# A change to a kernel

A Trainium2 kernel in raw Bass. Each change is traced through the code before it is run; then its result is given, and at the end why.

## The inputs

From the reference program:

~~~python
D_MODEL = 1024
BATCH = 1
SEQ = 1024
DEPTH = 1
MIX_WIDTH = D_MODEL
RWKV_WIDTH = MIX_WIDTH // 2
RWKV_HEAD_DIM = 64
RWKV_HEADS = RWKV_WIDTH // RWKV_HEAD_DIM
RWKV_DECAY_LORA = 64
RWKV_AAA_LORA = 64
RWKV_GATE_LORA = 128
RWKV_GN_EPS = 64e-5
GLA_WIDTH = MIX_WIDTH - RWKV_WIDTH
GLA_HEADS = 4
GLA_DV = GLA_WIDTH // GLA_HEADS
GLA_DK = GLA_DV // 2
GLA_KEY_WIDTH = GLA_HEADS * GLA_DK
GLA_GATE_LORA = 16
GLA_GATE_TEMP = 16.0
GLA_CHUNK = 64
CONV_WIDTH = 3
PLE_DIM = 256
D_FF = -(-8 * D_MODEL // (3 * 256)) * 256
NORM_EPS = 1e-6
RWKV_SPLITS = (RWKV_WIDTH, 2 * RWKV_WIDTH, 3 * RWKV_WIDTH,
               3 * RWKV_WIDTH + 2 * RWKV_DECAY_LORA,
               3 * RWKV_WIDTH + 2 * RWKV_DECAY_LORA + RWKV_AAA_LORA)
RWKV_IN_WIDTH = RWKV_SPLITS[-1] + RWKV_GATE_LORA
GLA_SPLITS = (2 * GLA_KEY_WIDTH + GLA_WIDTH, 2 * GLA_KEY_WIDTH + 2 * GLA_WIDTH)
GLA_IN_WIDTH = GLA_SPLITS[-1] + 2 * GLA_GATE_LORA
IN_WIDTH = RWKV_IN_WIDTH + GLA_IN_WIDTH
GRID_W = 64
def setup_inputs(seed=0):
    out = dict(first_inputs(seed))
    for name, value in second_inputs(seed + 1).items():
        if name != "x":
            out[name + "_2"] = value
    return out
def setup_inputs(seed=0):
    import zlib
    import numpy as np
    out = dict(_drawn_inputs(seed))
    spreads = {}
    factors = {'rwkv_ln_b': 5.857,
     'gla_a_up': 3.0,
     'ple_gate_b': 8.0,
     'ctx_2': 6.264,
     'c_ctx_2': 3.003,
     'b_ada_2': 3.407,
     'norm1_g_2': 8.0,
     'norm2_g_2': 22.074,
     'dw_bias_2': 36.919,
     'conv_ln_g_2': 51.803,
     'conv_ln_b_2': 47.371,
     'rpb_2': 25.1,
     'final_g_2': 21.769}
    for name, (base, spread) in spreads.items():
        noise = np.random.default_rng([zlib.crc32(name.encode()), seed]).standard_normal(out[name].shape)
        drawn = base * np.exp(spread * noise) if base else spread * noise
        out[name] = __import__('jax').numpy.asarray(drawn.astype(out[name].dtype))
    for name, factor in factors.items():
        out[name] = (out[name] * factor).astype(out[name].dtype)
    return out
~~~

## The kernel

This version passes the check below. Parts that the changes do not touch are left out, as marked.

~~~python
import math
from contextlib import ExitStack
import numpy as np
import concourse.bass as bass
from concourse import mybir
F32 = mybir.dt.float32
F32R = mybir.dt.float32r
ALU = mybir.AluOpType
ACTF = mybir.ActivationFunctionType
AX = mybir.AxisListType
PART = 128
TOK = 1024
# ... lines 13 to 15 left out
CH = 64
# ... lines 17 to 37 left out
def constants():
# ... lines 39 to 82 left out
    hb = (t[:, None] // CH) == (t[None, :] // CH)
    c["head_ones"] = hb.astype(f)
# ... lines 85 to 99 left out
class Count:
    real = False
    def __init__(self, nc, name, step):
        self.sem, self.step, self.n, self.at = nc.alloc_semaphore(name), step, 0, {}
    def one(self, *name):
        self.n += 1
        if name:
            self.at[name] = self.n
        return self.sem, self.step
# ... lines 109 to 121 left out
    def wait_ge(self, *marks):
        for counter, n in marks:
            if counter.real and n > self.seen.get(counter, 0):
                self.seen[counter] = n
                self.e.wait_ge(counter.sem, n * counter.step)
# ... lines 127 to 154 left out
class Kernel:
# ... lines 156 to 254 left out
    def plan_block1(self):
# ... lines 256 to 330 left out
        self.XT, self.S = ([sb(n, [PART, LANES, CH]) for k in range(2)] for n in ("s_XT", "s_S"))
# ... lines 332 to 336 left out
        self.AR, self.MM = ([sb(n, [PART, LANES, 2, CH]) for k in range(3)] for n in ("s_AR", "s_MM"))
# ... lines 338 to 355 left out
        self.H = put(64, "H", rows)
# ... lines 357 to 672 left out
        after = {(j, 1): (lambda t=j - 2: decays(t)) for j in range(2, 6)}
        after[0, 1] = lambda: self.over_pe("x", NBLK, self.x_w[0][:].rearrange("p a b -> p (a b)"))
# ... lines 675 to 803 left out
    def gla_scan_pe(self):
# ... lines 805 to 814 left out
        for u in range(-2, NSUB):
# ... lines 816 to 822 left out
            if u >= 0:
                Qs, S, P, KeT, chunk = self.g_Qs[u % 2], self.g_S[u % 2], self.g_P[u % 2], self.g_KeT[u % 2], self.gla_chunk(u)
# ... lines 825 to 827 left out
                for d in range(2):
                    pe.wait_ge(dve["g_P", u, d])
                    for l in range(2):
                        for h, H in enumerate(H01):
                            at = ps[:, 6 + h, PART * d + CH * l:PART * d + CH * (l + 1)]
                            pe.e.matmul(at, S[H, 2 * d + l, :], Qs[H, 2 * d + l, GLEV, :], start=True, stop=False)
# ... lines 834 to 915 left out
    def gla_scan_dve(self):
# ... lines 917 to 923 left out
        def scores(n, d):
            SM, P = self.g_SM[d], self.g_P[n % 2][:, L[d]]
# ... lines 926 to 933 left out
        for u in range(-2, NSUB):
# ... lines 935 to 946 left out
            if 0 <= u < NSUB - 1:
                S = self.g_S[(u + 1) % 2][:].rearrange("p (d l) v -> p d (l v)", d=2)
                dve.wait_ge(pe["g_oo", u], act["g_dec", u], act["g_o", min(u, NBLK - 1)])
                dve.e.tensor_tensor(S, S, ps[:, 6:8, 256:512], ALU.add).then_inc(*dve.one("g_S", u))
# ... lines 951 to 1073 left out
        blocks, after = self.rwkv_blocks(), {}
# ... lines 1075 to 1210 left out
                self.scaled_kk_dve(j - 11)
        self.scaled_keys_dve(3)
        self.scaled_kk_dve(3)
        self.ada_bias_dve(11)
        self.ada_gain_dve()
        dve.wait_ge(self.pe["mod_rows"])
        dve.e.tensor_copy(self.mod_rows[:], self.ps[0:DC, 5, :]).then_inc(*dve.one("mod_rows"))
        self.meet(dve, "rwkv_in")
    def rwkv_zero_pool(self):
        pool = self.pool
        pool.wait_ge(self.pe["r", 14])
        for x in (self.ZZ[0][:], self.ZZ[1][:], self.B[:, 0:4, :]):
            pool.e.memset(x, 0.0).then_inc(*pool.one())
    def blocks_there(self, eng, counter, n, ks):
        nd = self.dram["nd"]
        for k in ks:
            for d in range(2):
                eng.e.dma_start(self.N16[4 * k:4 * k + 4, d], nd[n % 2, 4 * d:4 * d + 4, 16 * k:16 * k + 16, 16 * (k % 4):16 * (k % 4) + 16]) \
                    .then_inc(*counter.one("in", n))
    def inverse_back(self, eng, counter, n, ks):
        zd = self.dram["zd"]
        if n >= 2:
            eng.wait_ge(self.pe["l4", n - 2, 1], self.dve["zz", n - 2, 1])
        for k in ks:
            eng.e.dma_start(self.ZZ[n % 2][16 * k:16 * k + 16, :, :, :, 16 * (k % 4):16 * (k % 4) + 16].rearrange("i x d w c -> i (x d w) c"),
                            zd[n % 2, k].rearrange("x d w i c -> i (x d w) c")).then_inc(*counter.one("in", n))
    def rwkv_scan_sp(self):
        sp, sg, pe, dve = self.sp, self.dram["sg"], self.pe, self.dve
        nd, zd = self.dram["nd"], self.dram["zd"]
        def sig(t):
            sp.wait_ge(pe["cum", t - 1, 1])
            sp.e.dma_start(self.sig[:], sg[:, t].rearrange("d p c -> p d c")).then_inc(*self.t_in.one("sig", t))
        sig(1)
        for n in range(NSUB):
            sp.wait_ge(dve["nm", n, 1])
            sp.e.dma_start(nd[n % 2].rearrange("l p c -> p l c"), self.NM[n % 3][:, :, 0, :]).then_inc(*self.t_n.one("out", n))
            if n:
                sp.wait_ge(self.t_z["out", n - 1], self.pool["zero"])
                self.inverse_back(sp, self.t_z, n - 1, range(0, 8, 2))
            sp.wait_ge(self.t_n["out", n])
            self.blocks_there(sp, self.t_n, n, range(0, 8, 2))
            if n % 2 and (n + 3) // 2 < NBLK:
                sig((n + 3) // 2)
            sp.wait_ge(dve["x16", n])
            sp.e.dma_start(zd[n % 2].rearrange("k x d w i c -> (k x) (d w i c)"), self.Z16[:].rearrange("p d w i c -> p (d w i c)")) \
                .then_inc(*self.t_z.one("out", n))
        sp.wait_ge(self.t_z["out", NSUB - 1])
        self.inverse_back(sp, self.t_z, NSUB - 1, range(0, 8, 2))
        self.meet(sp, "rwkv_scan")
    def hb(self, d, b, at=0):
        return self.ps[:, 4 * d + b, at:at + 256].rearrange("p (l t) -> p l t", t=CH)
    def fb(self, d, b):
        return self.ps[:, 4 * d + b, :].rearrange("p (l t) -> p l t", t=PART)
    def heads_pe(self, d, b, wide, at, terms, *name):
        pe = self.pe
        for x in range(4):
            for H in H01:
                for n, (lhsT, rhs) in enumerate(terms):
                    r, at_x = rhs(4 * d + x, H), x * wide + at
                    mm = pe.e.matmul(self.ps[H, 4 * d + b, at_x:at_x + r.shape[-1]], lhsT(4 * d + x, H), r, start=(n == 0), stop=(n == len(terms) - 1))
        mm.then_inc(*pe.one(*name))
    def cum_pe(self, t):
        pe = self.pe
        pe.wait_ge(self.t_in["sig", t])
        for d in range(2):
            for x in range(4):
                mm = pe.e.matmul(self.ps[:, 4 * d + 2 + x // 2, (x % 2) * 256:(x % 2) * 256 + 256], self.sig[:, d, blk(x)], self.tri[:, d, :],
                                 start=True, stop=True)
            mm.then_inc(*pe.one("cum", t, d))
    def rwkv_scan_pe(self):
        pe, act, dve, ps = self.pe, self.act, self.dve, self.ps
        for u in range(-2, NSUB):
            n, m = u + 2, u + 1
            if u >= 0:
                tok = [w[0] // CH for w in self.gla_where(u // 2, u % 2)]
                S, XT, AR, BKT, MM, NM = self.S[u % 2], self.XT[u % 2], self.AR[u % 3], self.BKT[u % 3], self.MM[u % 3], self.NM[u % 3]
                v = lambda l, H: self.VT[H, tok[l // 4], l % 4, :]
                for d in range(2):
                    pe.wait_ge(dve["scaled", u, d], self.pool["zero"])
                    if u % 2 and (u + 3) // 2 < NBLK:
# ... lines 1291 to 1296 stand in the diff
                for w, name in ((0, "gb"), (1, "gk")):
                    for d in range(2):
                        pe.wait_ge(dve["pr", n, d])
                        if u >= 0:
                            pe.wait_ge(dve["xt", u, d])
                        elif u == -1:
                            pe.wait_ge(act["BKT", 0, d])
                        self.heads_pe(d, w, PART, 0, ((lambda l, H: self.BK[H, l, w, :], lambda l, H: AR_n[H, l].rearrange("p a b -> p (a b)")),), name, n, d)
            if u >= 0:
                for d in range(2):
                    pe.wait_ge(act["Rn", u, d], dve["xt", u, d])
                    self.heads_pe(d, 2, CH, 256, ((lambda l, H: XT[H, l, :], lambda l, H: self.Rn[H, l, :]),), "uu", u, d)
            if u >= 0:
# ... lines 1310 to 1321 stand in the diff
                    pe.wait_ge(dve["nm", n, d])
                    for x in range(4):
                        for w in range(2):
                            for H in H01:
                                tr = pe.e.matmul(ps[H, 4 * d, x * PART + w * CH:x * PART + (w + 1) * CH], self.BK[H, 4 * d + x, w, :], self.eye[H, :],
                                                 start=True, stop=True)
                    tr.then_inc(*pe.one("tr", n, d))
            if 0 <= m < NSUB:
                NM_m, ZZ, ZZ2 = self.NM[m % 3], self.ZZ[m % 2], self.ZZ2
                pe.wait_ge(self.t_z["in", m], self.t_zb["in", m])
                for d in range(2):
                    if n < NSUB:
                        pe.wait_ge(act["BKT", n, d])
                    else:
                        pe.wait_ge(dve["xt", u, d])
                    self.heads_pe(d, 0, CH, 0, ((lambda l, H: NM_m[H, l, 0, :], lambda l, H: ZZ[H, l % 4, l // 4, 0, :]),), "p4", m, d)
            if 0 <= m < NSUB:
                for d in range(2):
                    pe.wait_ge(dve["t4", m, d])
                    if n < NSUB:
                        pe.wait_ge(dve["mm", n, d])
                    for x in range(4):
                        for H in H01:
                            pe.e.matmul(ps[H, 4 * d + 1, x * PART:x * PART + CH], ZZ[H, x, d, 1, :], self.T[H, 4 * d + x, :], start=True, stop=True)
                            mm = pe.e.matmul(ps[H, 4 * d + 1, x * PART + CH:(x + 1) * PART], self.T[H, 4 * d + x, :], ZZ[H, x, d, 1, :],
                                             start=True, stop=True)
                    mm.then_inc(*pe.one("l4", m, d))
            if u % 2 == 0 and (u + 4) // 2 < NBLK:
                if u >= 0:
                    pe.wait_ge(act["U", u, 1], dve["y", u, 1])
                else:
                    pe.wait_ge(act["Ei", 0, 1])
                self.cum_pe((u + 4) // 2)
            if 0 <= m < NSUB:
                for d in range(2):
                    pe.wait_ge(dve["zz", m, d])
                    self.heads_pe(d, 0, CH, 0, ((lambda l, H: NM_m[H, l, 0, :], lambda l, H: ZZ2[H, l, 0, :]),), "p5", m, d)
                for d in range(2):
                    pe.wait_ge(dve["t5", m, d])
                    self.heads_pe(d, 1, CH, 0, ((lambda l, H: self.T[H, l, :], lambda l, H: ZZ2[H, l, 1, :]),), "l5", m, d)
        self.meet(pe, "rwkv_scan")
    def exps_act(self, t):
        act, pe, dve, ps = self.act, self.pe, self.dve, self.ps
        L = [slice(0, 4), slice(4, 8)]
        for d in range(2):
            cum = ps[:, 4 * d + 2:4 * d + 4, :].rearrange("p b (l x t) -> p (b l) x t", l=2, x=2)
            act.wait_ge(pe["cum", t, d])
            if t:
                act.wait_ge(dve["pr", 2 * t - 1, d])
            act.e.activation(self.Ex[:, L[d]], cum[:, :, 1, :], ACTF.Exp).then_inc(*act.one())
            act.e.activation(self.En[:, L[d]], cum[:, :, 0, :], ACTF.Exp, scale=-1.0).then_inc(*act.one())
            act.e.activation(self.Ei[:, L[d]], cum[:, :, 0, :], ACTF.Exp).then_inc(*act.one("Ei", t, d))
    def rwkv_scan_act(self):
        pe, act, dve, ps = self.pe, self.act, self.dve, self.ps
        L = [slice(0, 4), slice(4, 8)]
        for u in range(-2, NSUB):
            if u >= 0:
                for d in range(2):
                    act.wait_ge(pe["rh", u, d])
                    act.e.activation(self.Rn[:, L[d]], self.hb(d, 2), ACTF.Copy, scale=-1.0).then_inc(*act.one("Rn", u, d))
                for d in range(2):
                    act.wait_ge(pe["uu", u, d])
                    act.e.activation(self.U[:, L[d]], self.hb(d, 2, 256), ACTF.Copy).then_inc(*act.one("U", u, d))
            if 0 <= u + 1 < NSUB:
                act.wait_ge(self.t_z["out", u + 1], self.pool["zero"])
                self.inverse_back(act, self.t_zb, u + 1, range(1, 8, 2))
            if u + 2 < NSUB:
                for d in range(2):
                    act.wait_ge(pe["tr", u + 2, d])
                    act.e.activation(self.BKT[(u + 2) % 3][:, L[d]].rearrange("p l w c -> p l (w c)"), self.fb(d, 0), ACTF.Copy) \
                        .then_inc(*act.one("BKT", u + 2, d))
                act.wait_ge(self.t_n["out", u + 2])
                self.blocks_there(act, self.t_nb, u + 2, range(1, 8, 2))
            if u % 2 == 0 and (u + 4) // 2 < NBLK:
                self.exps_act((u + 4) // 2)
        self.meet(act, "rwkv_scan")
    def rwkv_scan_pool(self):
        self.pool.e.memset(self.S[0][:], 0.0).then_inc(*self.pool.one("zero"))
        self.meet(self.pool, "rwkv_scan")
    def substitute_dve(self, n):
        dve = self.dve
        dve.wait_ge(self.t_n["in", n], self.t_nb["in", n])
        if n:
            dve.wait_ge(self.t_z["out", n - 1])
        dve.c.tensor_copy(self.Z16[:, :, 1], self.eye16[:]).then_inc(*dve.one())
        N, Z = self.N16[:, 0], self.Z16[:, 0, 1]
        def both(x, second, first, rest):
            return bass.AP(tensor=x.tensor, offset=x.offset + first, ap=[x.ap[0], [second - first, 2]] + rest)
        for s in range(15):
            p, q, k = 15 - s, s, 15 - s
            zn, nn = 512, 256
            part = self.tmp16[:, 0:2 * k * (s + 1)].rearrange("p (d i c) -> p d i c", d=2, i=k)
            rows = both(Z, zn + (q + 1) * 16, p, [[16, k], [1, s + 1]])
            pivot = both(Z, zn + q * 16, p * 16 + p, [[0, k], [1, s + 1]])
            col = both(N, nn + (q + 1) * 16 + q, p, [[16, k], [0, s + 1]])
            dve.c.tensor_tensor(part, col, pivot, ALU.mult).then_inc(*dve.one())
            dve.c.tensor_tensor(rows, rows, part, ALU.subtract).then_inc(*dve.one())
        dve.c.tensor_copy(self.Z16[:, :, 0], self.Z16[:, :, 1].rearrange("p d i c -> p d c i")).then_inc(*dve.one("x16", n))
    def rwkv_scan_dve(self):
        pe, act, dve, ps = self.pe, self.act, self.dve, self.ps
        L = [slice(0, 4), slice(4, 8)]
        rkv = self.rkv
        dve.e.memset(self.last[:], 1.0).then_inc(*dve.one())
        dve.wait_ge(self.t_misc["r_const"])
        for d in range(2):
            dve.at["scaled", 0, d] = dve.n
        def products(n):
            t, AR, F = n // 2, self.AR[n % 3], self.F[n % 3]
            where = self.gla_where(t, n % 2)
            for d in range(2):
                tok, s = where[d]
                tc, W = slice(s * CH, (s + 1) * CH), slice(tok, tok + CH)
                last = s * CH + (CH - 1 if d == 0 else 0)
                dve.wait_ge(act["Ei", t, d])
                if n >= 3:
                    dve.wait_ge(pe["yy", n - 3, d])
                if n:
                    dve.wait_ge(pe["tr", n - 1, d])
                dve.c.tensor_tensor(F[:, L[d]], self.last[:, L[d]], self.Ei[:, L[d], last:last + 1], ALU.mult).then_inc(*dve.one())
                dve.e.tensor_tensor(AR[:, L[d], 0], self.kk[:, :, W], self.Ex[:, L[d], tc], ALU.mult).then_inc(*dve.one())
                dve.e.tensor_tensor(self.BK[:, L[d], 0], self.bb[:, :, W], self.En[:, L[d], tc], ALU.mult).then_inc(*dve.one())
                dve.e.tensor_tensor(AR[:, L[d], 1], rkv[:, 0:4, W], self.Ei[:, L[d], tc], ALU.mult).then_inc(*dve.one())
                dve.e.tensor_tensor(self.BK[:, L[d], 1], rkv[:, 4:8, W], self.En[:, L[d], tc], ALU.mult).then_inc(*dve.one())
                dve.c.tensor_copy(self.last[:, L[d]], self.Ei[:, L[d], last:last + 1]).then_inc(*dve.one("pr", n, d))
        products(0)
        for u in range(-2, NSUB):
            n, m = u + 2, u + 1
            if u >= 0:
                S, Sn = self.S[u % 2], self.S[(u + 1) % 2]
                for d in range(2):
                    dve.wait_ge(pe["ss", u, d])
                    dve.e.tensor_tensor(Sn[:, L[d]], S[:, L[d]], self.hb(d, 3), ALU.add).then_inc(*dve.one("S", u, d))
            if n < NSUB:
                for w, to, name in ((0, self.NM[n % 3], "nm"), (1, self.MM[n % 3], "mm")):
                    for d in range(2):
                        dve.wait_ge(pe[("gb", "gk")[w], n, d])
                        dve.e.tensor_tensor(to[:, L[d]].rearrange("p l a b -> p l (a b)"), self.fb(d, w),
                                            rep(self.gram_mask[:, d].rearrange("p a b -> p (a b)"), 4), ALU.mult).then_inc(*dve.one(name, n, d))
            if u >= 0:
                for d in range(2):
# ... lines 1462 to 1471 stand in the diff
                for d in range(2):
                    dve.wait_ge(pe["p4", m, d])
                    dve.e.tensor_tensor(self.T[:, L[d]], self.hb(d, 0), rep(self.lev_mask[:, 0, d], 4), ALU.mult).then_inc(*dve.one("t4", m, d))
            if 0 <= m < NSUB:
                for d in range(2):
                    dve.wait_ge(pe["l4", m, d])
                    dve.e.tensor_tensor(self.ZZ2[:, L[d]], self.ZZ[m % 2][:, :, d],
                                        self.fb(d, 1).rearrange("p l (w c) -> p l w c", w=2), ALU.subtract).then_inc(*dve.one("zz", m, d))
                for d in range(2):
                    dve.wait_ge(pe["p5", m, d])
                    dve.e.tensor_tensor(self.T[:, L[d]], self.hb(d, 0), rep(self.lev_mask[:, 1, d], 4), ALU.mult).then_inc(*dve.one("t5", m, d))
                for d in range(2):
                    dve.wait_ge(pe["l5", m, d])
                    dve.e.tensor_tensor(self.XT[m % 2][:, L[d]], self.ZZ2[:, L[d], 1], self.hb(d, 1), ALU.subtract).then_inc(*dve.one("xt", m, d))
            if n < NSUB:
                self.substitute_dve(n)
        self.meet(dve, "rwkv_scan")
    def rwkv_out_sp(self):
        sp, i = self.sp, self.i
        for dst, src in ((self.r_hones[:], i["k_head_ones"]), (self.r_hsel2[:], i["k_head_sel"]), (self.r_gup[:], i["rwkv_g_up"][0]),
                         (self.r_sglo2[:], self.dram["lo"][2])):
            sp.e.dma_start(dst, src).then_inc(*self.t_misc.one("ro"))
        sp.e.dma_start(self.rkv[:, 8:12, :], self.dram["v"]).then_inc(*self.t_keep.one("v_back"))
        sp.e.dma_start(self.B[:, 4:8, :], self.dram["y_gla"]).then_inc(*self.t_in.one("y_gla_back"))
        self.chunks_sp("o", self.o_w, "w_out")
        self.meet(sp, "rwkv_out", self.t_misc["ro"], self.t_in["y_gla_back"])
    def chunks_sp(self, tag, dst, name, *free):
        self.sp.wait_ge(*free)
        for k in range(DC):
            self.sp.e.dma_start(dst[:, k, :], self.i[name][0][blk(k), :]).then_inc(*self.t_k[k].one(tag, k))
    def chunk_high_act(self, tag, high, x, k):
        self.act.wait_ge(self.t_k[k][tag, k])
        self.part_act(high[:, k, :], x[:, k, :], tag, "wh", k)
    def low_in_place(self, eng, low, x, high, *name):
        eng.e.tensor_tensor(low, x, high.bitcast(F32), ALU.subtract).then_inc(*eng.one(*name))
    def head_sum_pe(self, src, base, *name):
        pe = self.pe
        for h in range(2):
            mm = pe.e.matmul(self.ps[:, base + h, :], self.r_hones[:], src[:, half(h)], start=True, stop=True)
        mm.then_inc(*pe.one(*name))
    def rwkv_out_pe(self):
        pe, dve, act = self.pe, self.dve, self.act
        pe.wait_ge(self.t_misc["ro"])
        for c in range(5):
            if c < 4:
                if c:
                    pe.wait_ge(dve["ro_bv", c - 1])
                self.head_sum_pe(self.B[:, c, :], 0, "ro_mean", c)
                pe.wait_ge(dve["ro_y", c], dve["ro_rk", c])
                self.head_sum_pe(self.rkv[:, c, :], 0, "ro_bonus", c)
                pe.wait_ge(act["ro_sq", c])
                self.token_sums_pe(self.r_sq[c % 2][:], self.r_hsel2[:], 16 * c, NBLK, "ro_sums", c)
            if c:
                if c >= 2:
                    pe.wait_ge(dve["ro", c - 2])
                for h in range(2):
                    mm = pe.e.matmul(self.ps[:, 2 + h, :], self.r_gup[:, blk(c - 1)], self.r_sglo2[:, half(h)], start=True, stop=True)
                mm.then_inc(*pe.one("ro_gate", c - 1))
                pe.wait_ge(act["ro_wide", c - 1])
                for t in range(NBLK):
                    tr = pe.e.transpose(self.ps[:, 6 + t // 4, (t % 4) * PART:(t % 4 + 1) * PART], self.r_wide[(c - 1) % 2][:, blk(t)], self.ident[:])
                tr.then_inc(*pe.one("ro_over", c - 1))
        self.meet(pe, "rwkv_out")
    def rwkv_out_act(self):
        act, dve, pe = self.act, self.dve, self.pe
        for c in range(5):
            if c < 4:
                act.wait_ge(dve["ro_y", c])
                if c >= 2:
                    act.wait_ge(pe["ro_sums", c - 2])
                act.e.activation(self.r_sq[c % 2][:], self.B[:, c, :], ACTF.Square).then_inc(*act.one("ro_sq", c))
                act.wait_ge(dve["ro_var", c])
                act.e.activation(self.st[:, 1, 16 * c:16 * c + 16], self.st[:, 0, 16 * c:16 * c + 16], ACTF.Sqrt).then_inc(*act.one("ro_sqrt", c))
                act.wait_ge(dve["ro_inv", c])
                if c >= 2:
                    act.wait_ge(pe["ro_over", c - 2])
                act.e.activation(self.r_wide[c % 2][:].rearrange("p (b h w) -> p b h w", b=NBLK, h=2),
                                 self.st[:, 1, 16 * c:16 * c + 16].rearrange("p (b h) -> p b h", h=2).unsqueeze(3).to_broadcast([PART, NBLK, 2, CH]),
                                 ACTF.Copy).then_inc(*act.one("ro_wide", c))
                if c == 1:
# ... lines 1552 to 1838 left out
    def mlp_dve(self, tag, f, nblk, finish, hidden, add, early, tail=lambda t: None):
# ... lines 1840 to 2189 left out
        after = {(j, 0): (lambda j=j: self.context_product_pe(j)) for j in range(8, 16)}
        after[0, 0] = lambda: self.hx_turn_pe(NBLK - 2)
        after[1, 0] = lambda: self.hx_turn_pe(NBLK - 1)
        after[1, 1] = self.context_pe
        for n in range(4):
            after[9 + n, 1] = lambda n=n: self.values_turn_pe(n)
        after[13, 1] = lambda: self.swap_pe(4, self.kr[:, 0, :], 6, act["u", 12], act["VV", 3])
        after[15, 1] = lambda: self.swap_pe(5, self.kr[:, 1, :], 6, act["u", 13], dve["rope", 4])
# ... lines 2198 to 2701 left out
~~~

## The check

Each version is built for the chip and then run in the instruction-level simulator with its race detector on. The run must end, and the outputs must be finite and agree with the reference within bounds. A version can fail by a data race, a semaphore race, a deadlock, NaN or inf, wrong values, a read of memory that it has not written, or a refusal by the build. The simulator fills memory that was never written with NaN and refuses most reads of bytes that still belong to an earlier tile.

## Change 1, to the kernel above

~~~diff
--- before.py
+++ after.py
@@ -1291,6 +1291,8 @@
                         pe.wait_ge(act["Ei", (u + 3) // 2, d])
                     elif u:
                         pe.wait_ge(act["U", u - 1, d])
+                    if u:
+                        pe.wait_ge(dve["y", u - 1, d])
                     self.heads_pe(d, 2, CH, 0, ((lambda l, H: MM[H, l, 0, :], v), (lambda l, H: AR[H, l, 0, :], lambda l, H: S[H, l, :])), "rh", u, d)
             if n < NSUB:
                 AR_n = self.AR[n % 3]
@@ -1310,12 +1312,11 @@
                 for d in range(2):
                     pe.wait_ge(act["U", u, d])
                     if u:
-                        pe.wait_ge(dve["y", u - 1, d])
+                        pe.wait_ge(dve["S", u - 1, d])
                     self.heads_pe(d, 3, CH, 0, ((lambda l, H: BKT[H, l, 1, :], v), (lambda l, H: BKT[H, l, 0, :], lambda l, H: self.U[H, l, :])), "ss", u, d)
             if u >= 0:
                 for d in range(2):
-                    pe.wait_ge(dve["S", u, d])
-                    self.heads_pe(d, 3, CH, 0, ((lambda l, H: S[H, l, :], lambda l, H: AR[H, l, 1, :]), (v, lambda l, H: MM[H, l, 1, :]),
+                    self.heads_pe(d, 2, CH, 0, ((lambda l, H: S[H, l, :], lambda l, H: AR[H, l, 1, :]), (v, lambda l, H: MM[H, l, 1, :]),
                                                 (lambda l, H: self.U[H, l, :], lambda l, H: NM[H, l, 1, :])), "yy", u, d)
             if n < NSUB:
                 for d in range(2):
@@ -1462,10 +1463,11 @@
                     tok = self.gla_where(u // 2, u % 2)[d][0]
                     yv = self.B[:, 0:4, tok:tok + CH]
                     dve.wait_ge(pe["yy", u, d], self.pool["zero"])
-                    dve.e.tensor_tensor(yv, yv, self.hb(d, 3), ALU.add).then_inc(*dve.one("y", u, d))
+                    dve.e.tensor_tensor(yv, yv, self.hb(d, 2), ALU.add).then_inc(*dve.one("y", u, d))
             if u + 3 < NSUB:
                 products(u + 3)
             if u >= 0 and m < NSUB:
+                dve.wait_ge(dve["S", u, 1])
                 for d in range(2):
                     dve.e.tensor_tensor(Sn[:, L[d]], Sn[:, L[d]], rep_last(self.F[m % 3][:, L[d]], CH), ALU.mult).then_inc(*dve.one("scaled", m, d))
             if 0 <= m < NSUB:
~~~

### Trace

1. Hunks in order.
- PE `rh`: adds `pe.wait_ge(dve["y", u - 1, d])` when `u` is nonzero.
- PE `ss`: its wait changes from `y[u-1,d]` to `S[u-1,d]`.
- PE `yy`: loses `wait_ge(dve["S", u, d])`; its output moves from bank 4d+3 to bank 4d+2, columns 0..255.
- DVE `y`: reads `self.hb(d, 2)`.
- DVE `scaled`: preceded by a self-wait on `S[u,1]`.

2. Geometry. `heads_pe(d, 2, CH, 0, ...)` writes four 64-column blocks, 0..255, on partition halves H. `hb(d, 2)` views the same 256 columns of bank 4d+2 as (l t). `rh` also uses 0..255; `uu` uses 256..511. The add has one PSUM input. Writer and reader agree.

3. Does `yy` destroy live data? For u=0, PE issues rh, gb, gk, uu, ss, yy. `uu` waits `act["Rn", u, d]`, so ACT has read rh for both d. `ss` waits `act["U", u, d]` for both d before the first `yy`, so columns 256..511 have been read too. Each `yy` group opens with `start=True`, which by the Trainium skill's PSUM page clears only has-written bits, over the bank and the written quadrants. The rh and uu groups there are already stopped, and yy's own groups run one after another. Nothing live is lost, and no ACT read of bank 2 or 6 remains.

4. Can PE overwrite bank 4d+2 while DVE reads `y`? The next writer at odd u is `rh[u+1]`; at even u it can be `cum_pe`. `rh[1]` waits `scaled[1,d]`, which follows `y[0,0]` and `y[0,1]` in the single DVE counter, and also waits `y[0,d]`. A middle trip, u=8, waits `scaled[8,d]` and `y[7,d]`; u=15 waits `scaled[15,d]` and `y[14,d]`. `cum_pe` waits `dve["y", u, 1]`, a count above y[u,0], S[u,0] and S[u,1], so both banks 2 and 3 are free. `uu[u+1]` follows that rh. Closed on every writer.

5. ACT reading cum in banks 2 and 3 against the new PE writes: at odd u, rh waits `act["Ei", (u + 3) // 2, d]` while blocks remain. For u=0 there is no such wait. ACT issues `exps_act(1)` at u=-2, then BKT 1 at u=-1; PE at u=-1 waits `act["BKT", n, d]` with n=1 before p4. Ei 1 is therefore behind it by ACT's count.

6. Bank 4d+3 now holds only ss and cum. `S[u,d]` may read it while PE runs yy, but yy is in a different bank. `ss[u+1]` waits `S[u,d]`, already implied by `scaled[u+1]`. The PE `tr` work goes to bank 4d after `nm[n,d]`. No conflict remains.

7. What did the removed S wait order besides the bank? yy reads S[u%2], AR, MM, NM, VT and U, whereas `S[u]` writes S[(u+1)%2]. S[u%2] is next written by `S[u+1]`, which waits `ss[u+1]`, after yy[u] on PE, where matmuls complete in program order. AR is guarded by `pe["yy", n - 3, d]`, NM and MM by gb/gk of u+3, U by `uu[u+1]`.

8. The lost wait also ordered DVE `S[u]` before DVE `scaled[u+1]`, through yy and y. The VectorE page warns that same-engine read-after-write needs a semaphore. The new `dve.wait_ge(dve["S", u, 1])` stands before both scaled instructions, and its count covers S[u,0] as well. It closes exactly that gap. The mark is incremented earlier in the same trip, so it cannot hang.

9. B's accumulation: y may revisit a token chunk a previous trip wrote with the other direction. Before, ss waited y[u-1]; now rh[u] waits `scaled[u,d]` and y[u-1,d], and y[u] waits yy[u] after it. Still ordered for both directions.

10. Deadlock: rh[u] needs y[u-1], which needs yy[u-1], earlier on PE. S[u] needs ss[u]; nm[n] needs gb[n]; tr then needs nm[n]. All of gb, gk, uu and ss precede tr, and yy has lost a wait. At u=15 no scaled, nm or cum is issued. No cycle; no increments were added, so counts elsewhere hold.

11. After the scan, `meet` ends each stream; its body is left out and not guessed at. The last y and S were likewise not waited on by PE in the loop before, so the change asks nothing new of it.

12. Weighing: no fault found. The riskiest new access is yy overwriting rh's columns and DVE's y read there; `pe.wait_ge(act["U", u, d])` and the added y wait in rh close it, with the DVE self-wait closing Sn. The forecast is a pass.

Verdict before the run: it passes the check (chance of passing: 94 in 100).

### Result

The version passed the check. It also gave the right result on a Trainium2 chip.

## Why change 1 passed

A near version failed with a data race:

~~~text
RaceCondition: Single-core race (core 0)
READ(s_S_122_170) without proper synchronization with prior op WRITE(s_S_122_170) which is DVE instruction #1442, but this READ is only synchronized with DVE instructions through #1440.
Prior Instruction I-26459 : DVE TensorTensor wait:S[pe]>=540 out=[dt.float32@s_S_122_170_set:[[512, 128], [1, 256]]] in=[dt.float32@s_S_123_171_set:[[512, 128], [1, 256]], dt.float32@ps_set+1536:[[4096, 128], [1, 256]]] op=AluOpType.add  update:S[dve]++1
[cut]
~~~

From that version to this one:

~~~diff
--- before.py
+++ after.py
@@ -1468,4 +1468,5 @@
                 products(u + 3)
             if u >= 0 and m < NSUB:
+                dve.wait_ge(dve["S", u, 1])
                 for d in range(2):
                     dve.e.tensor_tensor(Sn[:, L[d]], Sn[:, L[d]], rep_last(self.F[m % 3][:, L[d]], CH), ALU.mult).then_inc(*dve.one("scaled", m, d))
~~~

The case is most delicate at DVE's two touches of `Sn`. `S[u]` adds into `Sn`, and in the same trip `scaled` reads and rewrites it. The VectorE page warns that the drain after each op does not make a same-engine read-after-write safe, and that AWS's compiler treats one as needing a semaphore. In the kernel before, PE's `yy` waited `dve["S", u, d]`, and DVE's `y` waited `pe["yy", u, d]`, so the order came back to DVE through PE. The change drops the first link; `dve.wait_ge(dve["S", u, 1])` replaces it, its count covering both halves.

The near version differs only by lacking that line. Its message names the earlier write: a DVE add into `s_S_122_170` that reads `ps_set+1536`. With 512 fp32 per bank that is bank 3, so it is the `S` add for d=0. The read was ordered only through DVE #1440, short of write #1442. The message does not print the reader; it is likely the `scaled` multiply.

The bank move holds too. `uu` and `ss` wait for ACT's reads of bank 4d+2 before `yy` overwrites it. DVE's read there is covered by `y[u-1]` before the next `rh`, and by `y[u,1]` before `cum_pe`.

The trace in hindsight. The forecast was right. Step 8 decided it: it names the lost order from `S` to `scaled` and the self-wait that restores it. Step 11 is false in "The last y and S were likewise not waited on by PE in the loop before". At u=15 the old `yy` still ran `pe.wait_ge(dve["S", u, d])`, so PE did wait on the last S; only the last y went unwaited. Its "asks nothing new" therefore rested on the left-out body of `meet`. The two passes settle that doubt for the simulator and for the chip run given. The other steps recount correctly.

To carry over. When a cross-engine wait is removed, check whether it also ordered two instructions of one VectorE queue on the same buffer, and find the wait on the producer's count that now does so.
